# A change to a kernel

A Trainium2 kernel in raw Bass. Each change is traced through the code before it is run; then its result is given, and at the end why.

## The inputs

From the reference program:

~~~python
D_MODEL = 1024
BATCH = 1
SEQ = 256
DEPTH = 1
HEAD_DIM = 64
A_HEADS = 8
B_HEADS = 8
N_SELF_HEADS = A_HEADS + B_HEADS
W_A = A_HEADS * HEAD_DIM
W_B = B_HEADS * HEAD_DIM
MOBA_BLOCK = 256
MOBA_TOPK = 3
MOBA_Q_CHUNK = 64
Q_BLOCK = 128
DSA_KV_RANK = 256
IDX_HEADS = 8
IDX_DIM = 32
DSA_TOPK = 256
REL_BUCKETS = 32
REL_MAX_DIST = 128
X_HEADS = 4
W_X = X_HEADS * HEAD_DIM
MEM_LEN = 256
N_GROUPS = 4
EXPERTS_PER_GROUP = 8
N_EXPERTS = N_GROUPS * EXPERTS_PER_GROUP
EXPERT_TOPK = 2
D_EXPERT = 512
MOE_BLOCK = 256
EPS = 1e-6
NEG = -1e30
OFF_AQ = 0
OFF_AK = OFF_AQ + W_A
OFF_AV = OFF_AK + W_A
OFF_BQ = OFF_AV + W_A
OFF_CKV = OFF_BQ + W_B
OFF_IQ = OFF_CKV + DSA_KV_RANK
OFF_IK = OFF_IQ + IDX_HEADS * IDX_DIM
OFF_IW = OFF_IK + IDX_DIM
OFF_GA = OFF_IW + IDX_HEADS
OFF_GB = OFF_GA + D_MODEL
IN_COLS = OFF_GB + D_MODEL
kernel_name = 'hybrid_moba_dsa_hmoe_block'
_drawn_inputs = setup_inputs
def setup_inputs(seed: int = 0) -> dict:
    key = jax.random.key(seed)
    ks = jax.random.split(key, 26)
    def nrm(k, shape, scale):
        return jax.random.normal(k, shape, jnp.float32) * scale
    def gain(k, shape):
        return 1.0 + 0.02 * jax.random.normal(k, shape, jnp.float32)
    L = DEPTH
    return {
        'x': nrm(ks[0], (BATCH, SEQ, D_MODEL), 1.0),
        'mem': nrm(ks[1], (BATCH, MEM_LEN, D_MODEL), 1.0),
        'rel_bias': nrm(ks[2], (REL_BUCKETS, N_SELF_HEADS), 0.5),
        'final_norm': gain(ks[3], (D_MODEL,)),
        'norm_mix': gain(ks[4], (L, D_MODEL)),
        'w_in': nrm(ks[5], (L, D_MODEL, IN_COLS), D_MODEL ** -0.5),
        'ckv_norm': gain(ks[6], (L, DSA_KV_RANK)),
        'w_uk': nrm(ks[7], (L, DSA_KV_RANK, W_B), DSA_KV_RANK ** -0.5),
        'w_uv': nrm(ks[8], (L, DSA_KV_RANK, W_B), DSA_KV_RANK ** -0.5),
        'w_oa': nrm(ks[9], (L, W_A, D_MODEL), W_A ** -0.5),
        'w_ob': nrm(ks[10], (L, W_B, D_MODEL), W_B ** -0.5),
        'w_out': nrm(ks[11], (L, D_MODEL, D_MODEL), D_MODEL ** -0.5),
        'norm_x': gain(ks[12], (L, D_MODEL)),
        'mem_norm': gain(ks[13], (L, D_MODEL)),
        'wq_x': nrm(ks[14], (L, D_MODEL, W_X), D_MODEL ** -0.5),
        'wk_x': nrm(ks[15], (L, D_MODEL, W_X), D_MODEL ** -0.5),
        'wv_x': nrm(ks[16], (L, D_MODEL, W_X), D_MODEL ** -0.5),
        'wo_x': nrm(ks[17], (L, W_X, D_MODEL), W_X ** -0.5),
        'norm_moe': gain(ks[18], (L, D_MODEL)),
        'w_group': nrm(ks[19], (L, D_MODEL, N_GROUPS), D_MODEL ** -0.5),
        'b_group': nrm(ks[20], (L, N_GROUPS), 0.01),
        'w_router': nrm(ks[21], (L, D_MODEL, N_EXPERTS), D_MODEL ** -0.5),
        'b_router': nrm(ks[22], (L, N_EXPERTS), 0.01),
        'w1': nrm(ks[23], (L, N_EXPERTS, D_MODEL, D_EXPERT), D_MODEL ** -0.5),
        'w3': nrm(ks[24], (L, N_EXPERTS, D_MODEL, D_EXPERT), D_MODEL ** -0.5),
        'w2': nrm(ks[25], (L, N_EXPERTS, D_EXPERT, D_MODEL), D_EXPERT ** -0.5),
    }
def setup_inputs(seed=0):
    import zlib
    import numpy as np
    out = dict(_drawn_inputs(seed))
    spreads = {}
    factors = {'final_norm': 9.034,
     'ckv_norm': 4.828,
     'norm_x': 4.887,
     'mem_norm': 4.769,
     'b_group': 33.496,
     'b_router': 43.473,
     'norm_moe': 8.0}
    for name, (base, spread) in spreads.items():
        noise = np.random.default_rng([zlib.crc32(name.encode()), seed]).standard_normal(out[name].shape)
        drawn = base * np.exp(spread * noise) if base else spread * noise
        out[name] = jnp.asarray(drawn.astype(out[name].dtype))
    for name, factor in factors.items():
        out[name] = (out[name] * factor).astype(out[name].dtype)
    return out
~~~

## The kernel

This version passes the check below. Parts that the changes do not touch are left out, as marked.

~~~python
import math
from contextlib import ExitStack
import numpy as np
import concourse.bass as bass
from concourse import mybir
ALU = mybir.AluOpType
ACT = mybir.ActivationFunctionType
AX_X = mybir.AxisListType.X
F32 = mybir.dt.float32
F32R = mybir.dt.float32r
I32 = mybir.dt.int32
BF16 = mybir.dt.bfloat16
P = 128
T, D = 256, 1024
TT = T // P
KD = D // P
# ... lines 17 to 24 left out
GROUPS, PER_GROUP = 4, 8
EXPERTS = GROUPS * PER_GROUP
D_E = 512
FC = D_E // P
N_RT = GROUPS + EXPERTS
# ... lines 30 to 41 left out
STEPS = EXPERTS // SHARE
# ... lines 43 to 57 left out
K_ID, K_CAUSAL, K_SLOT = 0, P, 4 * P
# ... lines 59 to 62 left out
def shape_constants():
# ... lines 64 to 75 left out
    for m, n in enumerate(dist):
# ... lines 77 to 125 left out
def decoder_layer(nc, x, mem, rel_bias, final_norm, norm_mix, w_in, ckv_norm, w_uk, w_uv, w_oa, w_ob,
                  w_out, norm_x, mem_norm, wq_x, wk_x, wv_x, wo_x, norm_moe, w_group, b_group,
                  w_router, b_router, w1, w3, w2, consts, buckets, below, out):
    with ExitStack() as ctx:
        def sb(name, shape, dt=F32):
            return ctx.enter_context(nc.sbuf_tensor(name, shape, dt))
        def sem(name):
            return ctx.enter_context(nc.semaphore(name))
# ... lines 134 to 168 left out
        memory_kv_data = sb("memory_kv_data", [P, D])
        kbT = memory_kv_data[:].rearrange("p (a b) -> p a b", a=4)
        kmT = memory_kv_data[:, 0:512].rearrange("p (a b) -> p a b", a=2)
        vm = memory_kv_data[:, 512:1024].rearrange("p (a b) -> p a b", a=2)
# ... lines 173 to 176 left out
        w_rt = sb("w_rt", [P, KD, GROUPS + EXPERTS])
        b_rt = sb("b_rt", [P, GROUPS + EXPERTS])
        gain = sb("gain", [P, 5, KD])
        qscale = sb("qscale", [P, TT])
        gain_c = sb("gain_c", [P, 2])
        rel_sb = sb("rel_sb", [BUCKETS, 2 * HEADS])
        half = sb("half", [P, 2])
        ssq = sb("ssq", [P, 6, 2])
        var = sb("var", [P, 6, 2])
        ssq_left = sb("ssq_left", [P, 1, 2])
        var_left = sb("var_left", [P, 2])
        rstd = sb("rstd", [P, 6, 2])
        top8 = sb("top8", [P, 2, 8])
        nmax = sb("nmax", [P, 8, 4])
        esum = sb("esum", [P, 8, 4])
        erec = sb("erec", [P, 8, 4])
        xnmax = sb("xnmax", [P, X_HEADS, 2])
        xsum = sb("xsum", [P, X_HEADS, 2])
        xrec = sb("xrec", [P, X_HEADS, 2])
        rs = sb("rs", [P, 4, TT])
        rl = sb("rl", [P, TT, GROUPS + EXPERTS])
        wanted = sb("wanted", [P, TT, 2, 8])
        most = sb("most", [P, 1])
        exact = sb("exact", [P, 2 * P], BF16)
        chosen = sb("chosen", [P, TT, EXPERTS], BF16)
        most_i = sb("most_i", [P, 1], I32)
        mem_sb = ga[:].rearrange("p a b -> p (a b)").rearrange("p (t d) -> p t d", t=TT)
        junk = gb
        relu = xn
        relu4 = relu[:].rearrange("p a b -> p (a b)")[:, 0:4 * 3 * P].rearrange("p (h c) -> p h c", h=4)
        bias_rows = probT[0:2 * HEADS, 0, 0, :]
# ... lines 208 to 213 stand in the diff
        qxT = iqT
        unpicked = score
        oxT = iqT
        def flat(buf):
            return buf.rearrange("p a b -> p (a b)")
        xprob = flat(ga[:]).rearrange("p (h t m) -> p h t m", h=X_HEADS, t=TT)
        xprobT = flat(xn[:]).rearrange("p (h m t) -> p h m t", h=X_HEADS, m=2)
        rt = memory_kv_data[:, 0:14 * TT * EXPERTS].rearrange("p (n t e) -> p n t e", n=14, t=TT)
        fgain = flat(gb)[:, 0:D]
        xT = ga
        xeT = x_sb[:, 0, :].rearrange("p (k s) -> p k s", k=KD)
        y_sb = x_sb[:, 1, :]
        silu_sb = flat(bqT)[:, 0:D_E]
        act_sb = flat(bqT)[:, D_E:2 * D_E]
        actT = flat(vb)[:, 0:D_E].rearrange("p (f s) -> p f s", f=FC)
        selwT = flat(vb)[:, D_E:D_E + T]
        sel = iqT[:, 0].rearrange("p (t e s) -> p t e s", t=TT, e=SHARE)
        selw = iqT[:, 1].rearrange("p (t e s) -> p t e s", t=TT, e=SHARE)
        ident = const[:, K_ID:K_ID + P]
        ps = ctx.enter_context(nc.psum_tensor("ps", [P, 8, 512], F32))
        turned = ps[:, 2:6, :].rearrange("p b (k t) -> p (b k) t", k=2)
        bias_dram = nc.dram_tensor("bias_rows_dram", [2 * HEADS, T + P], F32).ap()
        bias_rep = nc.dram_tensor("bias_rep_dram", [2 * HEADS, P, T + P], F32).ap()
# ... lines 237 to 242 stand in the diff
            sem("small_in"), sem("tab_in"), sem("bias_out"), sem("bias_repeated"), sem("bias_in"), sem("fgain_in"))
        slot_in = [sem(f"slot_in{i}") for i in range(MOE_RING)]
        extra_in = sem("extra_in")
        early_half_in = {q: sem(f"early_half_in{q}") for q in EARLY_HALF}
        chunk_used = sem("chunk_used")
        half_set = sem("half_set")
        squares = [sem(f"squares{t}") for t in range(TT)]
        rstd_set = [sem(f"rstd_set{t}") for t in range(TT)]
        xn_set = [sem(f"xn_set{t}") for t in range(TT)]
        mem_scaled = [sem(f"mem_scaled{t}") for t in range(TT)]
        turn_done = sem("turn_done")
        h_high_set, h_low_set = sem("h_high_set"), sem("h_low_set")
        split_high = sem("split_high")
        low_set = (sem("low_set_v"), sem("low_set_p"))
        o_split, merge_added, merge_high = sem("o_split"), sem("merge_added"), sem("merge_high")
        biasrow_done, biasrow_set = sem("biasrow_done"), sem("biasrow_set")
        proj_done = [sem(f"proj_done{i}") for i in range(2)]
        proj_free = [sem(f"proj_free{i}") for i in range(2)]
        idx_done, relu_set, idx_added = sem("idx_done"), sem("relu_set"), sem("idx_added")
        csq_done, crstd_set = sem("csq_done"), sem("crstd_set")
        s_done, s_read, max_set, exp_set, prob_set = (
            sem("s_done"), sem("s_read"), sem("max_set"), sem("exp_set"), sem("prob_set"))
        probT_done, probT_copied_a, probT_copied_v = (
            sem("probT_done"), sem("probT_copied_a"), sem("probT_copied_v"))
        o_done, o_copied = sem("o_done"), sem("o_copied")
        gates_set = sem("gates_set")
        merged_set = sem("merged_set")
# ... lines 270 to 315 left out
        def weights(name):
# ... lines 317 to 327 left out
        def part(buf, name):
            k, n = (KD, IKW) if name == "ikw" else weights(name)[1].shape[1:]
            return buf[:, SPLITS.index(name) % 2, 0:k * n].rearrange("p (k n) -> p k n", k=k)
        def pieces(name, buf):
            dst = part(buf, name)
            if name != "ikw":
                return [(weights(name)[1], dst)]
            keys = w_ikw[:, :, 0:IDX_DIM].unsqueeze(2).to_broadcast([P, KD, 3, IDX_DIM])
# ... lines 336 to 340 left out
        def weights_landed(eng, name):
# ... lines 342 to 345 left out
            else:
                chunk_landed(eng, weights(name)[0])
# ... lines 348 to 358 left out
        def _(sp):
# ... lines 360 to 362 left out
                if name in SPLITS:
                    weights_split(sp, SPLITS[SPLITS.index(name) - 1])
                    weights_split(sp, name)
                else:
                    job_computed(sp, name)
            def fill(name, parts, at=0):
                c = CHUNKS.index(name)
                s = CHUNK_SLOT[c]
                if s < RING and c >= RING:
                    chunk_done(LAST_JOB[CHUNKS[c - RING]])
                for src in parts:
                    n = src.shape[1] * src.shape[2]
                    dst = chunk(name)[:, at:at + n].rearrange("p (k n) -> p k n", n=src.shape[2])
                    sp.dma_start(dst, src).then_inc(slot_in[s], 16)
                    at += n
            x_v = x[0].rearrange("(t p) d -> p t d", p=P)
            sp.dma_start(x_sb[:, 0, :], x_v[:, 0, :]).then_inc(x_in[0], 16)
            sp.dma_start(x_sb[:, 1, :], x_v[:, 1, :]).then_inc(x_in[1], 16)
            sp.dma_start(ident, consts[:, 0:P]).then_inc(ident_in, 16)
            sp.dma_start(gain_rows, norm_mix[0].rearrange("(k p) -> k p", p=P)).then_inc(gain0_in, 16)
            sp.dma_start(halves("ckv_iq")[:, 0], cols(C_IQ, 256)).then_inc(iq_in, 16)
            sp.dma_start(w_ikw, cols(C_IK, IDX_DIM + IDX_HEADS)).then_inc(ikw_in, 16)
            sp.dma_start(rel_sb[:], rel_bias).then_inc(tab_in, 16)
            sp.dma_start(one_hot, buckets).then_inc(tab_in, 16)
            sp.dma_start(below_sb, below).then_inc(tab_in, 16)
            sp.dma_start(halves("ckv_iq")[:, 1], cols(C_CKV, 256)).then_inc(slot_in[0], 16)
            sp.dma_start(mem_sb, mem[0].rearrange("(t p) d -> p t d", p=P)).then_inc(mem_in, 16)
# ... lines 390 to 407 stand in the diff
            sp.wait_ge(bias_out, 16)
            sp.dma_start(bias_rep, bias_dram.unsqueeze(1).to_broadcast([2 * HEADS, P, T + P])).then_inc(bias_repeated, 16)
            fill("ga0", [cols(C_GA, 512)])
            sp.wait_ge(bias_repeated, 16)
            toeplitz = bass.AP(tensor=bias_rep.tensor, offset=P - 1,
                               ap=[[T + P - 1, P], [P * (T + P), 2 * HEADS], [1, T]])
            sp.dma_start(bias, toeplitz).then_inc(bias_in, 16)
            fill("ga1", [cols(C_GA + 512, 512)])
            fill("bq", [cols(C_BQ, 512)])
# ... lines 417 to 422 stand in the diff
            fill("ob", [w_ob[0].rearrange("(k p) n -> p k n", p=P)])
            expert_weights = (w1[0].rearrange("e (p k) n -> p e (k n)", k=KD),
                              w3[0].rearrange("e (p k) n -> p e (k n)", k=KD),
                              w2[0].rearrange("e (p f) n -> p e (f n)", f=FC))
            def load_unit(matrix, expert, s, signal):
                src = expert_weights[matrix][:, bass.ds(expert, 1), :]
                sp.dma_start(ring[s].unsqueeze(1), src).then_inc(signal, 16)
            def load_slice(matrix, expert, i, n, slot, signal):
                src = expert_weights[matrix][:, expert:expert + SHARE, i * n:(i + 1) * n]
                sp.dma_start(slot.rearrange("p (e n) -> p e n", e=SHARE), src).then_inc(signal, 16)
            def load(q):
                step, j = q // MOE_CHUNKS, q % MOE_CHUNKS
                s = MOE_SLOTS[ring_place(q) % MOE_RING]
                if step == 0 and j < 8:
                    load_slice(j % 2, 0, j // 2, SLICE, ring[s], slot_in[s])
                elif step == STEPS - 1 and j in (8, 9):
                    e = step * SHARE + 2 * (j - 8)
                    sp.dma_start(ring[s].rearrange("p (e n) -> p e n", e=2),
                                 expert_weights[2][:, e:e + 2, 0:2 * SLICE]).then_inc(slot_in[s], 16)
                elif step == STEPS - 1 and j == 10:
                    load_slice(2, step * SHARE, 2, SLICE, ring[s], slot_in[s])
                elif step == STEPS - 1 and j == 11:
                    for c in range(2):
                        n = 3 * SLICE + 512 * c
                        sp.dma_start(ring[s].rearrange("p (e c n) -> p c e n", e=SHARE, c=2)[:, c],
                                     expert_weights[2][:, step * SHARE:(step + 1) * SHARE,
                                                       n:n + 512]).then_inc(last_half_in if c else slot_in[s], 16)
# ... lines 450 to 498 left out
            sp.dma_start(fgain, final_norm.rearrange("(a d) -> a d", a=1).to_broadcast([P, D])).then_inc(fgain_in, 16)
# ... lines 500 to 523 left out
        def _(pe):
            def gains_turned():
                pe.wait_ge(gain0_in, 16)
                pe.transpose(ps[:, 1, 0:KD], gain_rows, ident[0:KD, 0:KD]).then_inc(gain0_turned, 1)
                keep_warm(1)
            def turn(src, ready, between=None):
                for t in range(TT):
# ... lines 531 to 533 left out
                    for b in range(4):
                        for k in range(2 * b, 2 * b + 2):
                            m = pe.transpose(turned[:, k, t * P:(t + 1) * P], src[:, t, k * P:(k + 1) * P], ident)
                        if t == TT - 1:
                            m.then_inc(turn_done, 1)
            def turn_residual(b):
                pe.wait_ge(resid_set, b + 1)
                for k in range(2 * b, 2 * b + 2):
                    for t in range(TT):
                        m = pe.transpose(turned[:, k, t * P:(t + 1) * P], x_sb[:, t, k * P:(k + 1) * P], ident)
# ... lines 544 to 557 left out
            def columns(name, w, src, blocks, width):
                o = begin(name)
                kk = w.shape[1]
                for i, c in enumerate(blocks):
# ... lines 562 to 566 left out
            def rows(name, w, src, tiles, c0, n):
                o = begin(name)
                kk = w.shape[1]
                for i, t in enumerate(tiles):
# ... lines 571 to 612 left out
                                              (wl if low else wh)[:, k, :],
                                              start=(t + k + low == 0 and x_ is src[0]), stop=(low == 1 and k == KD - 1),
                                              skip_group_check=True)
                end(m, name)
            def keep_warm(n):
                for _ in range(n):
                    pe.matmul(ps[:, 6, 0:P], score[:, 0:P], score[:, 0:P], start=True, stop=True)
            pe.wait_ge(zeros_set, 1)
            keep_warm(16)
            pe.wait_ge(ident_in, 16)
            turn(xn, xn_set, gains_turned)
            keep_warm(2)
            pe.wait_ge(tab_in, 48)
            m = pe.matmul(ps[0:2 * HEADS, 7, 0:3 * P], rel_sb[:], one_hot, start=True, stop=True)
            m.then_inc(biasrow_done, 1)
            o = begin("iq")
            wh, wl = part(w_high, "iq"), part(w_low, "iq")
            pe.wait_ge(split_high, 1)
            for j, (w, x_) in enumerate(((wh, h_high), (wl, h_high), (wh, h_low))):
                if j == 1:
                    weights_split(pe, "iq")
                for k in range(KD):
                    if k % 2 == 0 and j == 0:
                        pe.wait_ge((h_first_set, h_high_set)[k // 4], k // 2 % 2 + 1)
                    if k % 2 == 0 and j == 2:
                        pe.wait_ge(h_low_set, k // 2 + 1)
                    for i in range(2):
# ... lines 640 to 645 stand in the diff
            for k in range(KD):
                for j, (w, x_) in enumerate(((wh, h_high), (wh, h_low), (wl, h_high))):
                    m = pe.matmul(o[0:IKW, 0:T], w[:, k, :], x_[:, k, :], start=(k + j == 0),
                                  stop=(k == KD - 1 and j == 2))
            end(m, "ikw")
            def index_logits(b):
                for rows_of, keys in ((slice(0, P), slice(0, P)), (slice(P, T), slice(0, T))):
                    for h in range(4):
                        q = slice(32 * h, 32 * h + 32)
                        to = slice(rows_of.start, rows_of.start + keys.stop)
                        m = pe.matmul(ps[:, 2 + h, to], iqT[q, b, rows_of], ikT[q, keys], start=True, stop=True)
                m.then_inc(idx_done, 1)
            def first_keys():
                job_evacuated(pe, "iq")
# ... lines 660 to 665 stand in the diff
                                     ident[0:IDX_HEADS, 0:IDX_HEADS])
                m.then_inc(iw_turned, 1)
            split_rows("ckv", h, inside=first_keys)
            pe.wait_ge(relu_set, 1)
            index_logits(1)
            split_columns("aq0", h)
            split_columns("aq1", h)
            pe.wait_ge(relu_set, 2)
            turn(mem_sb, mem_scaled)
            job_evacuated(pe, "ckv")
            o = begin("ckvT")
            for r in range(2):
                for t in range(TT):
                    m = pe.transpose(o[:, r * T + t * P:r * T + (t + 1) * P],
                                     ckvn[:, t, r * P:(r + 1) * P], ident)
            end(m, "ckvT")
            split_columns("ak0", h)
            split_columns("ak1", h)
            def scores(n):
                if n == 0:
                    for name in ("aq0", "aq1", "ak0", "ak1"):
                        job_evacuated(pe, name)
                if n == 4:
                    for name in ("bq0", "bq1", "kb0", "kb1"):
                        job_evacuated(pe, name)
                if n >= 2:
                    pe.wait_ge(s_read, n - 1)
# ... lines 693 to 699 left out
            def turn_probs(n):
# ... lines 701 to 703 left out
                for h in range(2):
                    if n >= 1:
                        pe.wait_ge((probT_copied_a, probT_copied_v)[h], n)
                    for c in range(3):
                        m = pe.transpose(ps[:, 6 + h, c * P:(c + 1) * P], logit[:, n % 2, h, c * P:(c + 1) * P], ident)
# ... lines 709 to 823 left out
            def turn_cross(heads):
                for h in heads:
# ... lines 826 to 828 left out
                    for j in range(2):
                        for t in range(TT):
                            m = pe.transpose(ps[:, 6 + h % 2, j * T + t * P:j * T + (t + 1) * P],
                                             xprob[:, h, t, j * P:(j + 1) * P], ident)
# ... lines 833 to 846 left out
            def turn_for_router(i):
                pe.wait_ge(xresid_set, i + 1)
                for j in range(4):
                    k = 4 * (i % 2) + j
                    m = pe.transpose(ps[:, 2 + i, j * P:(j + 1) * P], x_sb[:, i // 2, k * P:(k + 1) * P], ident)
                m.then_inc(xturned, 1)
            def route(t, ks):
                for k in ks:
                    if k % 4 == 0:
                        pe.wait_ge(xT_copied, 2 * t + k // 4 + 1)
                    m = pe.matmul(ps[:, 6 + t, P:P + N_RT], xT[:, k, t * P:(t + 1) * P], w_rt[:, k, :],
# ... lines 858 to 880 left out
            def start_sum(t, c):
                pe.matmul(ps[:, 2 * t + c, :], ident, x_sb[:, t, 512 * c:512 * c + 512],
# ... lines 883 to 889 left out
            pe.matmul(ps[:, 5, 0:2 * EXPERTS], lt, chosen.rearrange("p t e -> p (t e)"), start=True, stop=False,
                      skip_group_check=True)
            pe.matmul(ps[:, 5, EXPERTS:2 * EXPERTS], one, chosen[:, 0, :], start=False, stop=True,
                      skip_group_check=True).then_inc(rank_done, 1)
            def counts():
                pe.matmul(ps[:, 6, 0:EXPERTS], one, chosen[:, 0, :], start=True, stop=False)
                pe.matmul(ps[:, 6, 0:EXPERTS], one, chosen[:, 1, :], start=False, stop=True).then_inc(count_done, 1)
            for t in range(TT):
                pe.wait_ge(xn_set[t], 2)
            def expert_step(it, unit, slices_in=False, slices_out=False):
# ... lines 900 to 961 left out
                for t in range(TT):
                    m = pe.transpose(ps[:, 7, t * P:(t + 1) * P], selw[:, t], ident)
# ... lines 964 to 967 left out
                for f in range(FC):
                    m = pe.transpose(ps[:, 6, f * P:(f + 1) * P], act_sb[:, f * P:(f + 1) * P], ident)
# ... lines 970 to 1026 left out
            with pe.If(fullest > SLOTS):
# ... lines 1028 to 1037 left out
                pe.matmul(ps[0:1, 6, 0:1], ident[:, 0:1], ident[:, 0:1], start=True, stop=True).then_inc(again_done, 1)
        @block.scalar
        def _(act):
# ... lines 1041 to 1045 left out
            def split_turned(n, b, g, high):
                act.wait_ge(turn_done, 4 * n + b + 1)
                for k in range(2 * b, 2 * b + 2):
                    m = act.activation(high[:, k, :], turned[:, k, :], ACT.Copy, scale=gain[:, g, k:k + 1])
# ... lines 1050 to 1059 left out
                u = SPLITS.index(name) + 2
                if u < len(SPLITS):
                    split_weights(u)
            def copy_job(name, dst, src=None):
                o = job_computed(act, name)
                evacuates(act.activation(dst, o if src is None else src(o), ACT.Copy), name)
            for t in range(TT):
                act.wait_ge(x_in[t], 16)
                square(x_sb[:, t, :], 0, t, xn[:, t, :], squares[t])
            act.wait_ge(rstd_set[1], 1)
            act.activation(xn[:, 1, :], x_sb[:, 1, :], ACT.Copy, scale=rstd[:, 0, 1:2]).then_inc(xn_set[1], 1)
            split_weights(0)
            act.wait_ge(gain0_set, 1)
            for b in range(2, 4):
                split_turned(0, b, 0, h_high)
            split_weights(1)
            act.wait_ge(mem_in, 16)
            square(mem_sb[:, 0, :], 1, 0, junk[:, 0:4, :].rearrange("p a b -> p (a b)"), squares[0])
            copy_job("iq", iqT[:].rearrange("p a b -> p (a b)"))
            after("iq")
            o = job_computed(act, "ikw")
            act.activation(ikT[2 * IDX_DIM:3 * IDX_DIM, :], o[2 * IDX_DIM:3 * IDX_DIM, 0:T], ACT.Copy)
            act.activation(ikT[3 * IDX_DIM:, :], o[2 * IDX_DIM:3 * IDX_DIM, 0:T], ACT.Copy).then_inc(keys_set, 1)
            act.wait_ge(keys_set, 2)
            act.wait_ge(iw_scaled, 1)
            act.sem_inc(proj_free[job("ikw")[0]], 1)
            after("ikw")
            act.wait_ge(idx_done, 1)
# ... lines 1088 to 1094 stand in the diff
            after("ckv")
            act.wait_ge(idx_done, 2)
            act.wait_ge(idx_added, 1)
            act.activation(relu4, ps[:, 2:6, 0:3 * P], ACT.Relu).then_inc(relu_set, 1)
            act.wait_ge(crstd_set, 1)
            for t in range(TT):
                m = act.activation(ckvn[:, t, :].rearrange("p (k q) -> p k q", k=2),
                                   o[:, t * RANK:(t + 1) * RANK].rearrange("p (q k) -> p k q", k=2),
                                   ACT.Copy, scale=rstd[:, 4, t:t + 1])
            evacuates(m, "ckv")
            def pair(buf, i):
                return buf[:, 2 * i:2 * i + 2, :].rearrange("p a b -> p (a b)")
            def by_rows(o):
                return o.rearrange("p (t n) -> p t n", t=TT)
            for name, buf in (("aq", aqT), ("ak", akT)):
                for i in range(2):
                    copy_job(f"{name}{i}", pair(buf, i))
                    after(f"{name}{i}")
                if name == "aq":
                    for b in range(4):
                        split_turned(1, b, 1, mT_high)
                    o = job_computed(act, "ckvT")
                    for r in range(2):
                        m = act.activation(ckvT[:, r, :], o[:, r * T:(r + 1) * T], ACT.Copy, scale=gain_c[:, r:r + 1])
                    evacuates(m, "ckvT")
            def exps(n):
                act.wait_ge(max_set, n + 1)
                for h in range(2):
# ... lines 1123 to 1148 left out
            for i in range(2):
                copy_job(f"av{i}", av[:, :, 256 * i:256 * i + 256], by_rows)
                after(f"av{i}")
                if i == 0:
                    exps(0)
            for n in range(1, 9):
                if n == 4:
                    act.wait_ge(exact_set, 1)
                    copy_job("kb0", pair(kbT, 0))
                    copy_job("kb1", pair(kbT, 1))
                    copy_job("vb0", vb[:, 0, :])
                    copy_job("vb1", vb[:, 1, :])
                ahead, between = STEP_JOBS[n]
                if ahead:
                    evacuate_job(ahead)
                    after(ahead)
                copy_probT(n - 1)
                if n < 8:
                    exps(n)
                if between:
                    evacuate_job(between)
                copy_o(n - 1)
                if between:
                    after(between)
            for i in range(4):
                after(f"ob{i}")
                act.wait_ge(merge_added, i + 1)
# ... lines 1176 to 1182 stand in the diff
                if i:
                    split_turned(2, i - 1, 2, tT_high)
            act.wait_ge(resid_set, 4)
            square(x_sb[:, 0, :], 2, 0, xn[:, 0, :], squares[0])
            split_turned(2, 3, 2, tT_high)
            after("out3")
            for c in range(2):
                copy_job(f"qx{c}", qxT[:, c, :], lambda o: o[:, 0:T])
            def cross_exp(h):
                act.wait_ge(xmax_set, h + 1)
                for t in range(TT):
                    m = act.activation(xprob[:, h, t, :], ps[:, 2 + h, t * MEM:(t + 1) * MEM], ACT.Exp,
                                       scale=qscale[:, t:t + 1], bias=xnmax[:, h, t:t + 1],
                                       accum_out=xsum[:, h, t:t + 1])
                m.then_inc(xexp_set, 1)
            def cross_copy(h):
                act.wait_ge(xpT_done, h + 1)
                act.activation(xprobT[:, h].rearrange("p a b -> p (a b)"), ps[:, 6, :], ACT.Copy).then_inc(xpT_copied_a, 1)
            cross_exp(0)
            cross_exp(1)
            cross_exp(2)
            cross_exp(3)
            cross_copy(0)
            copy_job("vm", vm.rearrange("p a b -> p (a b)"))
            cross_copy(2)
            for c in range(2):
                copy_job(f"ox{c}", oxT[:].rearrange("p a b -> p (a b)")[:, c * T:(c + 1) * T], lambda o: o[:, 0:T])
# ... lines 1210 to 1221 left out
            act.activation(rt[:, 13, :, 0:GROUPS], rt[:, 12, :, 0:GROUPS], ACT.Exp).then_inc(rexp_set, 1)
# ... lines 1223 to 1259 left out
        def _(dve):
# ... lines 1261 to 1272 left out
            def split_turned(i, b, g, high, low):
                if i == 0 and b < 2:
                    dve.wait_ge(h_first_set, b + 1)
                else:
                    dve.wait_ge(h_high_set, 4 * i + b - 1)
                for k in range(2 * b, 2 * b + 2):
                    m = dve.scalar_tensor_tensor(low[:, k, :], turned[:, k, :], gain[:, g, k:k + 1],
                                                 high[:, k, :].bitcast(F32), ALU.mult, ALU.subtract)
                m.then_inc(h_low_set, 1)
            def after(name):
                u = SPLITS.index(name) + 2
                if u < len(SPLITS) and SPLITS[u] not in POOL_LOW:
                    low_weights(dve, SPLITS[u])
            dve.memset(score[:, 0:P], 0.0).then_inc(zeros_set, 1)
            dve.memset(half[:], -0.5).then_inc(half_set, 1)
            dve.memset(wanted[:], -TAKEN)
            dve.wait_ge(rstd_set[0], 1)
            dve.tensor_scalar(xn[:, 0, :], x_sb[:, 0, :], rstd[:, 0, 0:1], None, ALU.mult).then_inc(xn_set[0], 1)
            dve.wait_ge(gain0_turned, 1)
            dve.tensor_copy(gain[:, 0, :], ps[:, 1, 0:KD]).then_inc(gain0_set, 1)
            dve.wait_ge(gain0_set, 1)
            for b in range(2):
                dve.wait_ge(turn_done, b + 1)
                for k in range(2 * b, 2 * b + 2):
                    m = dve.tensor_scalar(h_high[:, k, :], turned[:, k, :], gain[:, 0, k:k + 1], None, ALU.mult)
                m.then_inc(h_first_set, 1)
            low_weights(dve, SPLITS[0])
            for b in range(4):
                split_turned(0, b, 0, h_high, h_low)
            low_weights(dve, SPLITS[1])
# ... lines 1303 to 1308 stand in the diff
            dve.tensor_copy(ikT[0:2 * IDX_DIM, :], o[0:2 * IDX_DIM, 0:T]).then_inc(keys_set, 1)
            dve.tensor_scalar(iwT, o[3 * IDX_DIM:IKW, 0:T], IDX_HEADS ** -0.5 * IDX_DIM ** -0.5, None,
                              ALU.mult).then_inc(iw_scaled, 1)
            after("iq")
# ... lines 1313 to 1319 stand in the diff
            for b in range(2):
                dve.wait_ge(relu_set, b + 1)
                for h in range(4):
                    if b + h:
                        wait_marked()
                    for t in range(TT):
                        seg = slice(0, P) if t == 0 else slice(P, 3 * P)
                        first = const[:, K_CAUSAL:K_CAUSAL + 3 * P][:, seg]
                        m = dve.scalar_tensor_tensor(score[:, seg], relu4[:, h, seg], iw[:, t, 4 * b + h:4 * b + h + 1],
                                                     first if b + h == 0 else score[:, seg], ALU.mult, ALU.add)
                    if h < 3 or b == 1:
                        mark(m)
                    else:
                        m.then_inc(idx_added, 1)
                        dve.wait_ge(idx_added, 1)
                        after("ckv")
            wait_marked()
            segs = (slice(0, P), slice(P, 3 * P))
            for i in range(TOPK // 8):
                for t in range(TT):
                    m = dve.max(top8[:, t, :], score[:, segs[t]])
                mark(m)
                wait_marked()
                for t in range(TT):
                    m = dve.match_replace(score[:, segs[t]], top8[:, t, :], score[:, segs[t]], TAKEN)
                mark(m)
                wait_marked()
                if i % 2:
# ... lines 1348 to 1352 left out
            def logits(n):
# ... lines 1354 to 1365 left out
                if n >= 4:
                    then(dve.tensor_tensor(buf, buf, unpicked[:].unsqueeze(1).to_broadcast([P, 2, 3 * P]), ALU.add))
# ... lines 1368 to 1401 left out
                evacuate_a(ahead)
                copy_probT(n - 1)
                if n < 8:
                    logits(n)
                if ahead:
                    after(ahead)
                if n < 8:
                    normalise(n)
                if n == 5:
                    dve.wait_ge(gates_set, 1)
                evacuate_a(between)
                split_o(n - 1)
                if between:
                    after(between)
            dve.wait_ge(gates_set, 2)
            for i in range(4):
                o = job_computed(dve, f"ob{i}")
                evacuates(dve.tensor_tensor(pair(gb, i), o, pair(gb, i), ALU.mult), f"ob{i}")
                job_evacuated(dve, f"ob{i}")
                job_evacuated(dve, f"oa{i}")
                dve.tensor_tensor(pair(ga, i), pair(ga, i), pair(gb, i), ALU.add).then_inc(merge_added, 1)
                after(f"ob{i}")
                dve.wait_ge(merge_high, i + 1)
                dve.tensor_tensor(pair(h_low, i), pair(ga, i), pair(h_high, i).bitcast(F32),
                                  ALU.subtract).then_inc(merged_set, 1)
            after("km")
            def add_residual(name, part_x, signal, shaped=lambda o: o):
                o = job_computed(dve, name)
# ... lines 1430 to 1436 stand in the diff
                add_residual(f"out{i}", x_sb[:, :, 256 * i:256 * i + 256], resid_set,
                             lambda o: o.rearrange("p (t n) -> p t n", t=TT))
                if i < 3:
                    after(f"out{i}")
                if i:
                    split_turned(2, i - 1, 2, tT_high, tT_low)
            square(x_sb[:, 1, :], 2, xn[:, 1, :])
            split_turned(2, 3, 2, tT_high, tT_low)
            after("out3")
            for t in range(TT):
                dve.wait_ge(rstd_set[t], 3)
            dve.tensor_scalar(qscale[:], rstd[:, 2, :], SCALE, None, ALU.mult).then_inc(qscale_set, 1)
            dve.wait_ge(qscale_set, 1)
            def cross_max(h):
                dve.wait_ge(xs_done, h + 1)
                then(dve.tensor_reduce(xnmax[:, h, :], ps[:, 2 + h, :].rearrange("p (t m) -> p t m", t=TT), AX_X,
                                       ALU.max, negate=True))
                dve.tensor_tensor(xnmax[:, h, :], xnmax[:, h, :], qscale[:], ALU.mult).then_inc(xmax_set, 1)
            def cross_normalise(h):
                dve.wait_ge(xexp_set, h + 1)
                then(dve.reciprocal(xrec[:, h, :], xsum[:, h, :]))
                for t in range(TT):
                    m = dve.tensor_scalar(xprob[:, h, t, :], xprob[:, h, t, :], xrec[:, h, t:t + 1], None, ALU.mult)
                m.then_inc(xprob_set, 1)
            def cross_copy(h):
                dve.wait_ge(xpT_done, h + 1)
                dve.tensor_copy(xprobT[:, h].rearrange("p a b -> p (a b)"), ps[:, 7, :]).then_inc(xpT_copied_v, 1)
            cross_max(0)
# ... lines 1465 to 1477 left out
            for t in range(TT):
                dve.wait_ge(rstd_set[t], 4)
                dve.wait_ge(logits_done, t + 1)
                m = dve.scalar_tensor_tensor(rl[:, t, :], ps[:, 6 + t, P:P + N_RT], rstd[:, 3, t:t + 1], b_rt[:],
                                             ALU.mult, ALU.add)
            then(m)
            group = rl[:, :, 0:GROUPS]
            padded, em, picked = rt[:, 0, :, 0:8], rt[:, 1], rt[:, 2]
            dve.tensor_copy(rt[:, 0, :, 0:GROUPS], group)
# ... lines 1487 to 1490 left out
            for t in range(TT):
                m = dve.scalar_tensor_tensor(em[:, t, :].rearrange("p (g e) -> p g e", g=GROUPS),
                                             rt[:, 4, t, 0:GROUPS].unsqueeze(2).to_broadcast([P, GROUPS, PER_GROUP]), NEG,
                                             rl[:, t, GROUPS:].rearrange("p (g e) -> p g e", g=GROUPS), ALU.add, ALU.min)
# ... lines 1495 to 1503 left out
            dve.tensor_tensor(rt[:, 12, :, 0:GROUPS], group, wanted[:, :, 0, 0:1].to_broadcast([P, TT, GROUPS]),
                              ALU.subtract)
            dve.tensor_tensor(rt[:, 10], em, wanted[:, :, 1, 0:1].to_broadcast([P, TT, EXPERTS]),
# ... lines 1507 to 1509 left out
            rank = ps[:, 5, 0:2 * EXPERTS].rearrange("p (t e) -> p t e", t=TT)
            def read_counts():
                dve.wait_ge(count_done, 1)
                dve.tensor_reduce(most[:], ps[:, 6, 0:EXPERTS], AX_X, ALU.max).then_inc(count_read, 1)
                dve.wait_ge(count_read, 1)
                dve.tensor_copy(most_i[:], most[:]).then_inc(most_set, 1)
            def finish_routing():
                dve.wait_ge(routed, 1)
                dve.wait_ge(rexp_set, 1)
                dve.tensor_reduce(rs[:, 0, :], rt[:, 13, :, 0:GROUPS], AX_X, ALU.add)
# ... lines 1520 to 1523 left out
                then(dve.tensor_tensor(weight, rt[:, 6], rs[:, 3, :].unsqueeze(2).to_broadcast([P, TT, EXPERTS]),
                                       ALU.mult))
            slots = const[:, K_SLOT:K_SLOT + SLOTS].unsqueeze(1).unsqueeze(1).to_broadcast([P, TT, SHARE, SLOTS])
            def expert_step(it, experts, r, first=False):
# ... lines 1528 to 1532 left out
                dve.tensor_tensor(sel, (rank if first else place)[:, :, experts].unsqueeze(3)
                                  .to_broadcast([P, TT, SHARE, SLOTS]), slots, ALU.is_equal).then_inc(sel_made, 1)
                if first:
                    dve.tensor_copy(place, rank).then_inc(moved, 1)
                    for i in range(4):
                        dve.wait_ge(first_done, i + 1)
                        at = i // 2 * 2 * P
                        dve.tensor_tensor(xeT[:, 2 * i:2 * i + 2, :],
                                          ps[:, 6 + i % 2, at:at + 2 * P].rearrange("p (k s) -> p k s", k=2),
                                          gain[:, 3, 2 * i:2 * i + 2].unsqueeze(2).to_broadcast([P, 2, P]),
# ... lines 1543 to 1546 left out
                dve.tensor_tensor(selw, sel, weight[:, :, experts].unsqueeze(3).to_broadcast([P, TT, SHARE, SLOTS]),
# ... lines 1548 to 1550 left out
                for b in range(0 if first else 2):
                    dve.wait_ge(xe_done, it * 2 + b + 1)
                    dve.tensor_tensor(xeT[:, 4 * b:4 * b + 4, :], ps[:, 6 + b, :].rearrange("p (k s) -> p k s", k=4),
                                          gain[:, 3, 4 * b:4 * b + 4].unsqueeze(2).to_broadcast([P, 4, P]),
# ... lines 1555 to 1627 left out
NAMES = ["x", "mem", "rel_bias", "final_norm", "norm_mix", "w_in", "ckv_norm", "w_uk", "w_uv", "w_oa", "w_ob",
         "w_out", "norm_x", "mem_norm", "wq_x", "wk_x", "wv_x", "wo_x", "norm_moe", "w_group", "b_group",
         "w_router", "b_router", "w1", "w3", "w2"]
# ... lines 1631 to 1642 left out
~~~

## The check

Each version is built for the chip and then run in the instruction-level simulator with its race detector on. The run must end, and the outputs must be finite and agree with the reference within bounds. A version can fail by a data race, a semaphore race, a deadlock, NaN or inf, wrong values, a read of memory that it has not written, or a refusal by the build. The simulator fills memory that was never written with NaN and refuses most reads of bytes that still belong to an earlier tile. The race detector takes semaphore waits and drains, with what follows from them, as order. Queue order serves between TensorE's matmuls and transposes, except in the row-tile case below; on another engine it does not order a compute instruction's write after an earlier compute instruction's read, whatever the distance. It also counts as data races, when nothing orders them, two engines on one PSUM bank and 32-partition quadrant, reads included; two matmuls from different row tiles of one tiling mode into one bank and quadrant; and two Pool instructions in which different Q7 cores both read or both write the same 16 partitions, the cores being counted from each operand's start partition. A wait on an engine's compute instruction covers its earlier compute instructions. Most reads of SBUF or PSUM bytes last written under another tensor's name are refused, padding included.

## Change 1, to the kernel above

~~~diff
--- before.py
+++ after.py
@@ -208,6 +208,7 @@
         one_hot = probT[0:BUCKETS, 1, 0, :]
         below_sb = probT[0:2 * HEADS, 1, 1, :]
         gain_rows = memory_kv_data[0:KD, 512:512 + P]
+        late_gain_rows = memory_kv_data[0:3 * KD, 512 + 3 * P:512 + 4 * P]
         exact_rows = memory_kv_data[:, 512 + P:512 + 3 * P]
         iwT = memory_kv_data[0:IDX_HEADS, 0:T]
         ckvT = iqT
@@ -237,6 +238,8 @@
         mem_in, ident_in, const_in, gain_in = sem("mem_in"), sem("ident_in"), sem("const_in"), sem("gain_in")
         iq_in = sem("iq_in")
         x_in = [sem(f"x_in{t}") for t in range(TT)]
+        late_gains_in, late_gains_turned, late_gains_set = (
+            sem("late_gains_in"), sem("late_gains_turned"), sem("late_gains_set"))
         zeros_set, h_first_set = sem("zeros_set"), sem("h_first_set")
         gain0_in, gain0_turned, gain0_set = sem("gain0_in"), sem("gain0_turned"), sem("gain0_set")
         small_in, tab_in, bias_out, bias_repeated, bias_in, fgain_in = (
@@ -390,18 +393,10 @@
             sp.dma_start(const[:, P:], consts[:, P:K_KEPT]).then_inc(const_in, 16)
             sp.dma_start(exact_rows, consts[:, K_LT:]).then_inc(exact_in, 16)
             sp.dma_start(gain_c[:], ckv_norm[0].rearrange("(p k) -> p k", k=2)).then_inc(gain_in, 16)
-            with nc.allow_non_contiguous_dma(reason="gains of 1024 numbers, once"):
-                sp.dma_start(gain[:, 1, :], mem_norm[0].rearrange("(k p) -> p k", p=P)).then_inc(gain_in, 16)
+            for i, g in enumerate((mem_norm, norm_x, norm_moe)):
+                sp.dma_start(late_gain_rows[KD * i:KD * i + KD], g[0].rearrange("(k p) -> k p", p=P)).then_inc(late_gains_in, 16)
             fill("aq", [cols(C_AQ, 512)])
             fill("ak", [cols(C_AK, 512)])
-            with nc.allow_non_contiguous_dma(reason="gains of 1024 numbers, once"):
-                sp.dma_start(gain[:, 2, :], norm_x[0].rearrange("(k p) -> p k", p=P)).then_inc(small_in, 16)
-                sp.dma_start(gain[:, 4, :], norm_moe[0].rearrange("(k p) -> p k", p=P)).then_inc(small_in, 16)
-                sp.dma_start(w_rt[:, :, 0:GROUPS], w_group[0].rearrange("(k p) n -> p k n", k=KD)).then_inc(small_in, 16)
-            sp.dma_start(w_rt[:, :, GROUPS:], w_router[0].rearrange("(k p) n -> p k n", k=KD)).then_inc(small_in, 16)
-            sp.dma_start(gain[:, 3, :], norm_moe[0].rearrange("(p k) -> p k", k=KD)).then_inc(small_in, 16)
-            sp.dma_start(b_rt[:, 0:GROUPS], b_group.to_broadcast([P, GROUPS])).then_inc(small_in, 16)
-            sp.dma_start(b_rt[:, GROUPS:], b_router.to_broadcast([P, EXPERTS])).then_inc(small_in, 16)
             sp.wait_ge(biasrow_set, 1)
             sp.dma_start(bias_dram, bias_rows).then_inc(bias_out, 16)
             fill("av", [cols(C_AV, 512)])
@@ -417,6 +412,12 @@
             fill("uk_uv", [w[0].rearrange("(p k) n -> p k n", k=2) for w in (w_uk, w_uv)])
             fill("gb0", [cols(C_GB, 512)])
             fill("gb1", [cols(C_GB + 512, 512)])
+            with nc.allow_non_contiguous_dma(reason="weights of four groups, once"):
+                sp.dma_start(w_rt[:, :, 0:GROUPS], w_group[0].rearrange("(k p) n -> p k n", k=KD)).then_inc(small_in, 16)
+            sp.dma_start(w_rt[:, :, GROUPS:], w_router[0].rearrange("(k p) n -> p k n", k=KD)).then_inc(small_in, 16)
+            sp.dma_start(gain[:, 3, :], norm_moe[0].rearrange("(p k) -> p k", k=KD)).then_inc(small_in, 16)
+            sp.dma_start(b_rt[:, 0:GROUPS], b_group.to_broadcast([P, GROUPS])).then_inc(small_in, 16)
+            sp.dma_start(b_rt[:, GROUPS:], b_router.to_broadcast([P, EXPERTS])).then_inc(small_in, 16)
             sp.wait_ge(s_read, 4)
             fill("vx_ox", [wv_x[0].rearrange("(k p) n -> p k n", k=KD)])
             fill("oa", [w_oa[0].rearrange("(k p) n -> p k n", p=P)])
@@ -640,6 +641,8 @@
                         m = pe.matmul(o[:, i * T:(i + 1) * T], w[:, k, i * P:i * P + P], x_[:, k, :],
                                       start=(i + k + j == 0), stop=(k == KD - 1 and j == 2), skip_group_check=True)
             end(m, "iq")
+            pe.wait_ge(late_gains_in, 16 * 3)
+            pe.transpose(ps[:, 7, 3 * P:3 * P + 3 * KD], late_gain_rows, ident[0:3 * KD, 0:3 * KD]).then_inc(late_gains_turned, 1)
             o = begin("ikw")
             weights_split(pe, "ikw")
             wh, wl = part(w_high, "ikw"), part(w_low, "ikw")
@@ -660,6 +663,7 @@
                 pe.wait_ge(keys_set, 2)
                 index_logits(0)
                 pe.wait_ge(biasrow_set, 1)
+                pe.wait_ge(late_gains_set, 1)
                 pe.wait_ge(iw_scaled, 1)
                 for t in range(TT):
                     m = pe.transpose(ps[:, 7, IDX_HEADS * t:IDX_HEADS * t + IDX_HEADS], iwT[:, t * P:(t + 1) * P],
@@ -1088,7 +1092,8 @@
             act.activation(relu4, ps[:, 2:6, 0:3 * P], ACT.Relu).then_inc(relu_set, 1)
             act.wait_ge(rstd_set[0], 2)
             act.activation(mem_sb[:, 0, :], mem_sb[:, 0, :], ACT.Copy, scale=rstd[:, 1, 0:1]).then_inc(mem_scaled[0], 1)
-            act.wait_ge(gain_in, 16 * 2)
+            act.wait_ge(gain_in, 16)
+            act.wait_ge(late_gains_set, 1)
             o = job_computed(act, "ckv")
             for t in range(TT):
                 square(o[:, t * RANK:(t + 1) * RANK], 4, t, junk[:, 4 + t, :], csq_done)
@@ -1176,7 +1181,7 @@
                 act.activation(pair(h_high, i), pair(ga, i), ACT.Copy).then_inc(merge_high, 1)
             copy_job("km", kmT.rearrange("p a b -> p (a b)"))
             after("km")
-            act.wait_ge(small_in, 16 * 7)
+            act.wait_ge(small_in, 16 * 5)
             for i in range(4):
                 if i < 3:
                     after(f"out{i}")
@@ -1303,6 +1308,10 @@
             dve.wait_ge(tab_in, 48)
             dve.wait_ge(biasrow_done, 1)
             dve.tensor_tensor(bias_rows, ps[0:2 * HEADS, 7, 0:3 * P], below_sb, ALU.add).then_inc(biasrow_set, 1)
+            dve.wait_ge(late_gains_turned, 1)
+            dve.tensor_copy(gain[:, 1:3, :], ps[:, 7, 3 * P:3 * P + 2 * KD].rearrange("p (g k) -> p g k", g=2))
+            dve.tensor_copy(gain[:, 4, :], ps[:, 7, 3 * P + 2 * KD:3 * P + 3 * KD]).then_inc(late_gains_set, 1)
+            dve.wait_ge(late_gains_set, 1)
             dve.wait_ge(mem_in, 16)
             square(mem_sb[:, 1, :], 1, junk[:, 4:8, :].rearrange("p a b -> p (a b)"))
             o = job_computed(dve, "ikw")
@@ -1313,7 +1322,7 @@
             after("ikw")
             dve.wait_ge(rstd_set[1], 2)
             dve.tensor_scalar(mem_sb[:, 1, :], mem_sb[:, 1, :], rstd[:, 1, 1:2], None, ALU.mult).then_inc(mem_scaled[1], 1)
-            dve.wait_ge(gain_in, 16 * 2)
+            dve.wait_ge(gain_in, 16)
             dve.wait_ge(const_in, 16)
             dve.wait_ge(iw_turned, 1)
             then(dve.tensor_copy(iw[:], ps[:, 7, 0:TT * IDX_HEADS].rearrange("p (t h) -> p t h", t=TT)))
@@ -1430,7 +1439,7 @@
                 evacuates(dve.tensor_tensor(part_x, shaped(o), part_x, ALU.add), name)
                 job_evacuated(dve, name)
                 dve.sem_inc(signal, 1)
-            dve.wait_ge(small_in, 16 * 7)
+            dve.wait_ge(small_in, 16 * 5)
             dve.tensor_tensor(w_rt[:], w_rt[:], gain[:, 4, :].unsqueeze(2).to_broadcast([P, KD, N_RT]),
                               ALU.mult).then_inc(router_set, 1)
             for i in range(4):
~~~

### Trace

1. The diff, hunk by hunk.
   - `late_gain_rows` is a view of `memory_kv_data`, partitions 0:24, columns 896:1024.
   - Three semaphores are added: `late_gains_in`, `late_gains_turned`, `late_gains_set`.
   - SP: the strided load of `gain[:, 1, :]` (on `gain_in`) becomes three row loads on `late_gains_in`. The seven `small_in` loads leave this place.
   - SP: after `gb1`, five `small_in` loads return: two into `w_rt`, one into `gain[:, 3, :]`, two into `b_rt`.
   - PE: after `end(m, "iq")`, a wait and a transpose into `ps[:, 7, 384:408]`.
   - PE: `first_keys` gains a wait on `late_gains_set`.
   - ACT: `gain_in` goes from 32 to 16, with `late_gains_set` added; `small_in` goes from 112 to 80.
   - DVE: two copies from bank 7 into `gain[:, 1:3, :]` and `gain[:, 4, :]`, after the `bias_rows` add; `gain_in` 16 and `small_in` 80.

2. Does the new view overlap a live part of `memory_kv_data`? `gain_rows` is columns 512:640, `exact_rows` is 640:896, and `iwT` is 0:256 on partitions 0:8. The new view is 896:1024. The end, 1024, equals D, so it is in bounds. The printed views live at this time are disjoint. `kbT` covers these columns, but ACT first writes it at n == 4 from the computed `kb0` job, whose PE work follows the transpose in PE order. This closes.

3. Are the rows right? For i = 0, 1, 2 the destination partitions are 0:8, 8:16 and 16:24, and the source `(k p) -> k p` has 8 rows of 128. All 24 rows are written under `memory_kv_data`. Each DMA adds 16, and the PE waits for `16 * 3` = 48, the full sum, so every transfer has landed. The source rows are contiguous, 512 bytes each.

4. Is the transpose legal? Input is [24, 128], identity is [24, 24], output is [128, 24] fp32. `ident` was waited for by `pe.wait_ge(ident_in, 16)`. Column 384 + 8*i + k on partition p holds gain i at k*128 + p. DVE copies columns 384:400 as g = 0, 1 to gains 1 and 2, and 400:408 to gain 4. That is the layout the removed loads gave.

5. Semaphore counts. The old `small_in` had seven loads: gain 2, gain 4, two of `w_rt`, gain 3, two of `b_rt`. Five remain, so 80 is the full sum. `gain_in` keeps only the `gain_c` load, so 16 is full. ACT reads gains 1 and 2 after `act.wait_ge(late_gains_set, 1)`. DVE waits on the same semaphore immediately after its copies. The first copy carries no increment, but a wait on the second covers the earlier one on that engine. Gain 4 is used in the `w_rt` multiply much later. This closes.

6. Can the new waits deadlock? SP issues the three loads before `sp.wait_ge(biasrow_set, 1)`, with no wait printed in between from `const` on. PE waits only for these loads. DVE waits for `biasrow_done`, which PE signalled before `iq`, then for `late_gains_turned`. PE reaches that transpose without needing anything from DVE beyond the `iq` operands. `first_keys` then waits for `late_gains_set`, which DVE gives before the ikw reads. No cycle appears.

7. Who else uses PSUM bank 7 when the new transpose writes it? PE earlier issued `pe.matmul(ps[0:2 * HEADS, 7, 0:3 * P], rel_sb[:], one_hot, ...)` with `biasrow_done`. DVE later runs `dve.tensor_tensor(bias_rows, ps[0:2 * HEADS, 7, 0:3 * P], below_sb, ALU.add).then_inc(biasrow_set, 1)`. That read is bank 7, partitions 0:16, quadrant 0. The new transpose writes bank 7, partitions 0:128, quadrant 0 included. Columns 0:384 and 384:408 are disjoint. The Trainium skill's PSUM page says that disjoint columns do not help: any two engines on one bank and quadrant collide, and guarding must be by bank and quadrant.

8. Is the DVE read ordered before the transpose? The PE waits between `biasrow_done` and the transpose are these:
   - what `begin("iq")` holds (not printed), `split_high` at 1, and `weights_split(pe, "iq")`;
   - `h_first_set` and `h_high_set` for k = 0, 2, 4, 6;
   - `h_low_set` at 1, 2, 3, 4 in pass j == 2;
   - `late_gains_in` at 48.
   
   On DVE, `h_first_set` comes from the first split loop. `h_low_set` reaches 4 at the end of `split_turned(0, 3, 0, h_high, h_low)`. Then comes `low_weights(dve, SPLITS[1])`, then `wait_ge(tab_in, 48)`, `wait_ge(biasrow_done, 1)`, and only then the bank 7 read. The fourth `h_low_set` increment is thus earlier than the read in DVE's program, and waiting on it says nothing about the read.

9. Could another path carry the order? The read's own increment is `biasrow_set`. Its printed waiters are SP, which waits after issuing the three row loads, and PE in `first_keys`, which runs after the transpose. The DMA completion therefore cannot follow the read. `weights_split` for `iq` concerns the splitting of the first weights; even the split of `SPLITS[1]` on DVE precedes the read. `begin("iq")` is the first printed projection job, before any evacuation that follows the bias add. ACT's printed work before copying `iq` does not wait on `biasrow_set` either. No edge leads from the DVE read to the new transpose.

10. Is the opposite order present? DVE waits for `biasrow_done`, signalled by the matmul before `iq`. `late_gains_turned` is waited for only after the read is issued. So the transpose is not ordered before the read either. Both directions are open: PE can finish the `iq` matmuls while DVE still works through `low_weights(dve, SPLITS[1])` and the bias add.

11. The later bank 7 accesses. DVE's two gain copies wait for `late_gains_turned`. The `iwT` transposes into columns 0:16 now wait for both `biasrow_set` and `late_gains_set`, so they follow the copies. `keep_warm` uses bank 6. These close. The new wait in `first_keys` guards the later transposes, not the earlier one.

12. Remaining place: the moved `w_rt`, `b_rt` and `gain[:, 3, :]` loads write disjoint destinations, and the printed first use of `w_rt` is the DVE multiply after `small_in` 80. The new DVE copies write slots 1, 2 and 4, so they do not overlap the DMA of slot 3.

13. Weighing: layout, counts, legality and progress close. The one open item is the bank 7, quadrant 0 pair, the PE write of the late gains against the DVE read of the bias rows. It is unordered by every printed wait, whatever the timing, and the check counts it as a data race. The forecast is a data race on that pair.

Verdict before the run: it fails with a data race (chance of passing: 5 in 100).

### Result

The version failed with a data race.

~~~text
PsumBankConflict: PSUM bank conflict (core 0): PE WRITE(ps) and the earlier DVE READ(ps) both use PSUM bank 7, partitions 0-31, and nothing orders them: the earlier instruction is DVE instruction #21 and engine PE is only synchronized with DVE instructions through #18.
Prior Instruction I-4633 : DVE TensorTensor wait:S[biasrow_done]>=1 out=[dt.float32@slot_mixed_set+2048:[[4096, 16], [1, 384]]] in=[dt.float32@ps_set+3584:[[4096, 16], [1, 384]], dt.float32@slot_mixed_set+3200:[[4096, 16], [1, 384]]] op=AluOpType.add  update:S[biasrow_set]++1
Current Instruction I-651 :  PE Matmult wait:S[late_gains_in]>=48 out=[dt.float32@ps_set+3968:[[4096, 128], [1, 24]]] in=[dt.float32@const_set:[[544, 24], [1, 24]], dt.float32@memory_kv_data_set+896:[[1024, 24], [1, 128]]] start_tensor_calc=True stop_tensor_calc=True is_transpose=True tile_size=(32, 128) tile_position=(0, 0)  update:S[late_gains_turned]++1
~~~

## Trying a fix

Steps 7 to 9 found this. I-651 is the late-gains transpose, at 3968 = 7·512 + 384; I-4633 is the `bias_rows` read at 3584. PE knows DVE only through #18, not #21. The transpose needs `biasrow_set` at 1 first; the wait in `first_keys` comes too late.

~~~diff
--- before.py
+++ after.py
@@ -643,4 +643,5 @@
             end(m, "iq")
             pe.wait_ge(late_gains_in, 16 * 3)
+            pe.wait_ge(biasrow_set, 1)
             pe.transpose(ps[:, 7, 3 * P:3 * P + 3 * KD], late_gain_rows, ident[0:3 * KD, 0:3 * KD]).then_inc(late_gains_turned, 1)
             o = begin("ikw")
~~~

The only increment of `biasrow_set` sits on the DVE read itself, so the transpose follows it. DVE reaches that read from `biasrow_done`, `tab_in` and the split work, none of which printed waits tie to `ikw`, so no deadlock is expected. Later bank 7 writes already wait for `late_gains_set`. The remaining risk is a left-out dependency of `low_weights`, or a left-out wait on a changed count that the race hid. Chance of passing: 91 in 100.

The patched version passed the check.

The pass confirms that the added wait orders the transpose after the bias read and closes no cycle of waits; the patched version was not run on a chip. The patch cures the fault and keeps the whole change. It also holds the `ikw` matmuls, which come after the transpose in PE order, behind the DVE bias add. The `biasrow_set` wait in `first_keys` is now redundant. Nothing printed shows another place to mend.

## Why change 1 failed

The rule that decides the case is in the check and, as the trace says, in the Trainium skill's PSUM page: two engines on one bank and quadrant must be kept apart, whatever the columns. Before the change, the printed bank 7 writes that PE issues next after the bias matmul were the `iwT` transposes, and the `biasrow_set` wait in `first_keys` ordered those after the read.

If the accesses overlap in time, a run on the chip is harmed: the page reports `PSUM_COLLISION` and mostly wrong data for colliding readers. How often they would overlap was not measured.

The trace in hindsight. Steps 7 to 9 decided it and hold: the fourth `h_low_set` increment comes before the bias read, and PE waited for `biasrow_set` only in `first_keys`. Step 9 rested in part on unprinted `begin` and `weights_split`; the message settles that doubt.

To carry over. When an added transpose borrows spare columns of a PSUM bank, list every other engine's access to that bank and quadrant and find what orders each one before or after the new write. A wait placed after the write in its own queue does not order the write after an earlier access.
